# A change to a kernel

A Trainium2 kernel in raw Bass. Each change is traced through the code before it is run; then its result is given, and at the end why.

## The inputs

From the reference program:

~~~python
D_MODEL = 1024
BATCH = 1
SEQ = 512
DEPTH = 1
CHUNK = 64
D_MIX = D_MODEL
D_GMLP = D_MIX // 2
GMLP_GROUPS = 4
GMLP_GROUP_DIM = D_GMLP // GMLP_GROUPS
GMLP_BLOCK = 128
D_SB = D_MIX - D_GMLP
SB_HEADS = 8
SB_HEAD_DIM = D_SB // SB_HEADS
SB_QBLOCK = 128
N_EXPERTS = 64
TOP_K = 8
N_GROUPS = 8
TOPK_GROUPS = 4
D_EXPERT = D_MODEL // 4
D_SHARED = D_EXPERT
ROUTED_SCALE = 2.5
EPS = 1e-6
D_IN = 2 * D_GMLP + 3 * D_SB
kernel_name = 'hybrid_gmlp_stickbreak_moe_block'
_drawn_inputs = setup_inputs
def setup_inputs(seed: int = 0) -> dict:
    key = jax.random.key(seed)
    ks = jax.random.split(key, 24)
    n = lambda k, shape, s: jax.random.normal(k, shape, jnp.float32) * s
    L, D, E, F = DEPTH, D_MODEL, N_EXPERTS, D_EXPERT
    return {
        'x': n(ks[0], (BATCH, SEQ, D), 1.0),
        'c': n(ks[1], (BATCH, D), 1.0),
        'w_ada': n(ks[2], (L, D, 6 * D), 0.5 * D ** -0.5),
        'b_ada': n(ks[3], (L, 6 * D), 0.02),
        'g_pre_mix': 1.0 + n(ks[4], (L, D), 0.02),
        'w_in': n(ks[5], (L, D, D_IN), D ** -0.5),
        'ln_sgu_g': 1.0 + n(ks[6], (L, D_GMLP), 0.02),
        'ln_sgu_b': n(ks[7], (L, D_GMLP), 0.02),
        'w_spatial': n(ks[8], (L, GMLP_GROUPS, GMLP_BLOCK, GMLP_BLOCK), GMLP_BLOCK ** -0.5),
        'b_spatial': 1.0 + n(ks[9], (L, GMLP_GROUPS, GMLP_BLOCK), 0.1),
        'g_branch': 1.0 + n(ks[10], (L, D_MIX), 0.02),
        'w_out': n(ks[11], (L, D_MIX, D), D_MIX ** -0.5),
        'g_post_mix': 1.0 + n(ks[12], (L, D), 0.02),
        'g_pre_ffn': 1.0 + n(ks[13], (L, D), 0.02),
        'w_router': n(ks[14], (L, D, E), D ** -0.5),
        'router_bias': n(ks[15], (L, E), 0.01),
        'w_gate': n(ks[16], (L, E, D, F), D ** -0.5),
        'w_up': n(ks[17], (L, E, D, F), D ** -0.5),
        'w_down': n(ks[18], (L, E, F, D), F ** -0.5),
        'ws_gate': n(ks[19], (L, D, D_SHARED), D ** -0.5),
        'ws_up': n(ks[20], (L, D, D_SHARED), D ** -0.5),
        'ws_down': n(ks[21], (L, D_SHARED, D), D_SHARED ** -0.5),
        'g_post_ffn': 1.0 + n(ks[22], (L, D), 0.02),
    }
def setup_inputs(seed=0):
    import zlib
    import numpy as np
    out = dict(_drawn_inputs(seed))
    spreads = {}
    factors = {'g_pre_mix': 3.143,
     'ln_sgu_g': 6.824,
     'ln_sgu_b': 7.047,
     'g_branch': 4.027,
     'g_post_mix': 3.784,
     'g_post_ffn': 8.0}
    for name, (base, spread) in spreads.items():
        noise = np.random.default_rng([zlib.crc32(name.encode()), seed]).standard_normal(out[name].shape)
        drawn = base * np.exp(spread * noise) if base else spread * noise
        out[name] = __import__('jax').numpy.asarray(drawn.astype(out[name].dtype))
    for name, factor in factors.items():
        out[name] = (out[name] * factor).astype(out[name].dtype)
    return out
~~~

## The kernel

This version passes the check below. Parts that the changes do not touch are left out, as marked.

~~~python
from contextlib import ExitStack
import concourse.bass as bass
from concourse import mybir
F32 = mybir.dt.float32
F32R = mybir.dt.float32r
BF16 = mybir.dt.bfloat16
I32 = mybir.dt.int32
U32 = mybir.dt.uint32
ALU = mybir.AluOpType
ACT = mybir.ActivationFunctionType
AX_X = mybir.AxisListType.X
P = 128
D = 1024
# ... lines 14 to 19 stand in the diff
HD = 64
CHUNK = 64
E = 64
# ... lines 23 to 26 left out
F = 256
KF = F // P
# ... lines 29 to 32 left out
BANK = 512
OVER = TOPK * T // P
# ... lines 35 to 38 left out
def block_kernel(nc, x, c, w_ada, b_ada, g_pre_mix, w_in, ln_sgu_g, ln_sgu_b, w_spatial, b_spatial,
                 g_branch, w_out, g_post_mix, g_pre_ffn, w_router, router_bias, w_gate, w_up,
                 w_down, ws_gate, ws_up, ws_down, g_post_ffn, out):
    with ExitStack() as ctx:
        def sem(name):
            return ctx.enter_context(nc.semaphore(name))
        base = 16512
        def at(name, shape, dt, off):
            return nc.alloc_sbuf_tensor_at(name, shape, dt, offset=base + off)
        KB = 1024
# ... lines 49 to 51 left out
        yall = at("yall", [P, TT, 9, D], F32, 0)
        ada = at("ada", [P, 2, 2, D], F32, 0)
        acc = at("acc", [P, 2, D], F32, 16 * KB)
# ... lines 55 to 64 stand in the diff
        vv = at("vv", [P, TT, 512], F32, 128 * KB)
        wsd = at("wsd", [P, KF, D], F32, 40 * KB)
        ga1 = at("ga1", [P, D], F32, 136 * KB)
        a2 = at("a2", [P, D], F32, 140 * KB)
        wo = at("wo", [P, KD, D], F32, 48 * KB)
        beta = at("beta", [P, 2, 1280], F32, 32 * KB)
        rest = at("rest", [P, 2, 1280], F32, 80 * KB)
        wsgu = at("wsgu", [P, 2, KD, F], F32, 80 * KB)
        xs = at("xs", [P, TT, D], F32, 144 * KB)
# ... lines 74 to 82 stand in the diff
        ysb = at("ysb", [P, D], F32, 172 * KB)
        b2 = at("b2", [P, D], F32, 176 * KB)
        ga2 = at("ga2", [P, D], F32, 180 * KB)
# ... lines 86 to 110 left out
        wsp = at("wsp", [P, GROUPS, P], F32, small0 + 1280)
        wspt = at("wspt", [P, GROUPS, P], F32, small0 + 3328)
# ... lines 113 to 126 left out
        sc_col = small("sc_col", [P, KD], F32)
        a1c = small("a1c", [P, KD], F32)
        b1c = small("b1c", [P, KD], F32)
# ... lines 130 to 132 left out
        gb = small("gb", [P, KD], F32)
        bsp = small("bsp", [P, GROUPS], F32)
        rb = small("rb", [P, E], F32)
        wr = at("wr", [P, KD, E], F32, 36 * KB)
        stat = small("stat", [P, 6, TT], F32)
        var = small("var", [P, 6, TT], F32)
        root = small("root", [P, 6, TT], F32)
        rs = small("rs", [P, 6, TT], F32)
        nt = small("nt", [P, TT], F32)
# ... lines 142 to 169 left out
        ps = ctx.enter_context(nc.psum_tensor("ps", [P, 8 * BANK], F32))
        def bank(b, n=1):
            return ps[:, b * BANK:(b + n) * BANK]
        h_rows = nc.dram_tensor("h_rows", [T, D], F32, kind="Internal").ap()
        y_rows = nc.dram_tensor("y_rows", [9 * T, D], F32, kind="Internal").ap()
        c_in = sem("c_in")
        x_in = [sem(f"x_in{t}") for t in range(TT)]
        vec_in = sem("vec_in")
# ... lines 178 to 184 stand in the diff
        wr_in = sem("wr_in")
        const_ok = sem("const_ok")
        pool_step = sem("pool_step")
# ... lines 188 to 196 left out
        acc_ok = sem("acc_ok")
        mod_mm = sem("mod_mm")
        row_ok = sem("row_ok")
        ab_ok = sem("ab_ok")
        h1_tr = sem("h1_tr")
        h1_act = sem("h1_act")
        h1_dve = sem("h1_dve")
        wsp_tr = sem("wsp_tr")
        wsp_ok = sem("wsp_ok")
        proj_mm = sem("proj_mm")
        proj_ev = sem("proj_ev")
        vmean_ok = sem("vmean_ok")
        vn_ok = sem("vn_ok")
        mixed_mm = sem("mixed_mm")
        og_ok = sem("og_ok")
        og_tr = sem("og_tr")
        og_ev = sem("og_ev")
# ... lines 214 to 220 left out
        o_ev = sem("o_ev")
# ... lines 222 to 227 left out
        h2_out = [sem(f"h2_out{s}") for s in range(2)]
# ... lines 229 to 279 left out
        win_v = w_in.rearrange("(p k) n -> p k n", k=KD)
        wo_v = w_out.rearrange("(k p) n -> p k n", p=P)
        wg_v = w_gate.rearrange("e (p k) f -> e p (k f)", k=KD)
        wu_v = w_up.rearrange("e (p k) f -> e p (k f)", k=KD)
        wd_v = w_down.rearrange("e (p k) n -> e p (k n)", k=KF)
# ... lines 285 to 293 stand in the diff
        AOFF = {j: ZOFF[TT - 1 - j] for j in range(TT)}
        AW = {j: T - P * j for j in range(TT)}
        ST_X, ST_VS, ST_V, ST_G, ST_S, ST_O = range(6)
# ... lines 297 to 299 left out
            return tile[:, bass.ds(slot, 1), piece, c0:c1].rearrange("p s f -> p (s f)")
        def pair_out(ac, A, ct):
            ac.wait_ge(o_mm, 2 * ct + 2)
# ... lines 303 to 309 stand in the diff
            sp.dma_start(c_col[:, :], c.rearrange("(p k) -> p k", k=KD)).then_inc(c_in, 16)
            for t in range(TT):
                sp.dma_start(xs[:, t, :], x[t * P:(t + 1) * P, :]).then_inc(x_in[t], 16)
            for n in range(4 * len(CHUNKS)):
# ... lines 314 to 330 stand in the diff
            def load(e, slot, sems, before):
                for p_ in range(3):
                    before(p_)
                    load_piece(e, slot, sems, p_)
            def freed(n):
                sp.wait_ge(hi_ok, n)
                sp.wait_ge(lo_dve, n)
                sp.wait_ge(lo_pool, n)
# ... lines 339 to 341 left out
            for t in range(TT):
                sp.wait_ge(h2_ok, t + 1)
                sp.dma_start(h_rows[t * P:(t + 1) * P, :], h2p[:, t % 2].rearrange("p k q -> p (k q)"))\
                  .then_inc(h2_out[t % 2], 16)
            sp.wait_ge(lg_mm, 1)
            load_piece(1, 1, w_in_sem[1], 1)
            for t in range(TT):
                sp.wait_ge(sdn_ev, t + 1)
                sp.dma_start(y_rows[8 * T + t * P:8 * T + (t + 1) * P, :], ysh[:, t % 2, :])\
                  .then_inc(ysh_out[t % 2], 16)
            load_piece(1, 1, w_in_sem[1], 2)
            with sp.Fori(1, E // 2) as i:
                for s in range(2):
                    load(i * 2 + s, s, w_in_sem[s], lambda p_: freed(i * 6 + (3 * s - 5 + p_)))
            sp.wait_ge(over_ok, 1)
# ... lines 357 to 361 left out
            sp.wait_ge(scattered, n * 16 + 16 * E)
            for t in range(TT):
                if t == 0:
                    sp.wait_ge(ysh_out[0], 16 * TT // 2)
                    sp.wait_ge(ysh_out[1], 16 * TT // 2)
                sp.dma_start(yall[:, t], y_v[t]).then_inc(y_in[t], 16)
            for t in range(TT):
                sp.wait_ge(out_ok, t + 1)
                sp.dma_start(out[t * P:(t + 1) * P, :], xs[:, t, :]).then_inc(out_done, 16)
            sp.wait_ge(out_done, 16 * TT)
        @block.gpsimd
        def _(gp):
            step = [0]
            def then(ins):
                step[0] += 1
                ins.then_inc(pool_step, 1)
                gp.wait_ge(pool_step, step[0])
            last_row, last_routed = gp.to_reg(T - 1), gp.to_reg(TOPK * T - 1)
            def pick(tile, op, fill, pattern, mult, base_=0):
                return gp.affine_select(out=tile, in_=tile, compare_op=op, fill=fill, base=base_,
                                        pattern=pattern, channel_multiplier=mult)
# ... lines 383 to 391 left out
            pick(ident[:, :], ALU.not_equal, 1.0, [[-1, P]], 1)
            pick(identb[:, :], ALU.not_equal, 1.0, [[-1, P]], 1)
# ... lines 394 to 408 stand in the diff
            ins.then_inc(restart_ok, 1)
            for k in range(0, KD, 4):
# ... lines 411 to 424 left out
            gp.sem_inc(const_ok, 1)
            def gather(b):
                gp.wait_ge(idx_ok, b + 1)
                gp.sem_inc(gather_go, 1)
# ... lines 429 to 431 left out
            def scatter(b):
                gp.wait_ge(y_ok, b + 1)
                gp.wait_ge(idxs_ok, b + 1)
                gp.sem_inc(scatter_go, 1)
# ... lines 436 to 453 left out
            gp.wait_ge(h2_out[0], 16 * TT // 2)
            gp.wait_ge(h2_out[1], 16 * TT // 2)
# ... lines 456 to 472 left out
            gp.sem_inc(fill_ok, 1)
# ... lines 474 to 483 left out
        def _(ac):
            A = nc.scalar.activation
            step = [0]
            def then(ins):
                step[0] += 1
                ins.then_inc(a_step, 1)
                ac.wait_ge(a_step, step[0])
            def load(dst, src):
                ac.dma_start(dst, src).then_inc(vec_in, 16)
# ... lines 493 to 495 left out
            load(wsp[:, :, :], w_spatial.rearrange("g i j -> i g j"))
            with nc.allow_non_contiguous_dma(reason="two short vectors by column"):
                load(gb[:, :], g_branch.rearrange("(k p) -> p k", p=P))
                load(bsp[:, :], b_spatial.rearrange("g i -> i g"))
            load(lng[:, :], ln_sgu_g.partition_broadcast(P))
            load(lnb[:, :], ln_sgu_b.partition_broadcast(P))
            load(ga1[:, :], b_ada[GA1 * D:(GA1 + 1) * D].partition_broadcast(P))
            load(a2[:, :], b_ada[SC2 * D:(SC2 + 1) * D].partition_broadcast(P))
            load(b2[:, :], b_ada[SH2 * D:(SH2 + 1) * D].partition_broadcast(P))
            load(ga2[:, :], b_ada[GA2 * D:(GA2 + 1) * D].partition_broadcast(P))
# ... lines 506 to 508 left out
            A(sc_col[:, :], c_col[:, :], ACT.Silu).then_inc(sc_ok, 1)
            roots = [0]
            def take_root(st, c0=0, c1=TT):
                roots[0] += 1
                ac.wait_ge(var_ok, roots[0])
                A(root[:, st, c0:c1], var[:, st, c0:c1], ACT.Sqrt).then_inc(root_ok, 1)
            for t in range(TT):
                ac.wait_ge(x_in[t], 16)
# ... lines 517 to 555 stand in the diff
                    if h >= 2:
                        ac.wait_ge(att_tr, h - 1)
                    A(beta[:, h % 2], ps[:, 0:1280], ACT.Sigmoid).then_inc(beta_ok, 1)
                    A(rest[:, h % 2], ps[:, 0:1280], ACT.Sigmoid, scale=-1.0).then_inc(beta_ok, 1)
                if h >= 1:
# ... lines 561 to 564 left out
                    A(at_sb[:, g % 2, :], ps[:, 3 * BANK:3 * BANK + 1280], ACT.Copy).then_inc(a_ok, 1)
                if h >= 3 and h % 2 == 1:
                    pair_out(ac, A, (h - 3) // 2)
            pair_out(ac, A, 3)
            take_root(ST_X)
            def shared_silu(t):
# ... lines 571 to 573 left out
                A(sg[:, :], bank(SH_BANK[t])[:, 0:F], ACT.Silu).then_inc(ssg_ok, 1)
            def shared_evac(t):
# ... lines 576 to 578 left out
                A(sht[:, t % 2], bank(6)[:, 0:F].rearrange("p (k q) -> p k q", k=KF), ACT.Copy)\
                    .then_inc(sat_ev, 1)
            def shared_rows(t):
# ... lines 582 to 584 left out
                A(ysh[:, t % 2, :], bank(4, 2), ACT.Copy).then_inc(sdn_ev, 1)
            def high(b, wslot, rslot, piece, landed):
                ac.wait_ge(*landed)
                A(part(whi, wslot, piece, 0, 2048), raw[:, rslot, piece, :], ACT.Copy).then_inc(hi_ok, 1)
            for t in range(TT):
# ... lines 590 to 596 left out
                A(o_sb[:, t % 2, :], pa, ACT.Copy, scale=rs[:, ST_G, t:t + 1]).then_inc(wo_a, 1)
                ac.wait_ge(wo_o, t + 1)
                A(junk[:, :], o_sb[:, t % 2, :], ACT.Square, accum_out=stat[:, ST_S, t:t + 1]).then_inc(sumsq, 1)
                take_root(ST_S, t, t + 1)
                ac.wait_ge(wo_x, t + 1)
                A(junk[:, :], xs[:, t, :], ACT.Square, accum_out=stat[:, ST_O, t:t + 1]).then_inc(sumsq, 1)
# ... lines 603 to 624 left out
            def silu(b):
                ac.wait_ge(gu_mm, b + 1)
                A(sg[:, :], bank(2)[:, 0:F], ACT.Silu).then_inc(silu_ok, 1)
            def ht_high(b):
                ac.wait_ge(ht_tr, b + 1)
                A(hthi[:, :, :], bank(0, 2).rearrange("p (k q) -> p k q", k=KD), ACT.Copy).then_inc(hthi_ok, 1)
            def y_out(b):
                ac.wait_ge(scattered, b * 16)
                A(ysb[:, :], bank(4, 2), ACT.Copy).then_inc(y_ok, 1)
            def one(b, wslot, rslot, landed, first):
# ... lines 635 to 637 left out
                if first >= 1:
                    if first == 1:
                        ac.wait_ge(gu_mm, b)
                        A(sg[:, :], bank(2)[:, 0:F], ACT.Silu).then_inc(silu_ok, 1)
# ... lines 642 to 651 left out
                if first == 2:
                    A(ysb[:, :], bank(4, 2), ACT.Copy).then_inc(y_ok, 1)
# ... lines 654 to 674 left out
            for t in range(TT):
                ac.wait_ge(ysum_ok, t + 1)
                A(junk[:, :], yall[:, t, 0, :], ACT.Square, accum_out=stat[:, ST_S, t:t + 1]).then_inc(sumsq, 1)
                take_root(ST_S, t, t + 1)
        @block.tensor
        def _(pe):
            mm = pe.matmul
            def transpose(o, i):
                return pe.transpose(o, i, ident[:, :])
            pe.wait_ge(const_ok, 1)
# ... lines 685 to 711 stand in the diff
                    pe.wait_ge(row_ok, ch - 2)
                for hf in range(2):
# ... lines 714 to 748 stand in the diff
                    pe.wait_ge(beta_ok, 2 * h)
                for t in (3, 2, 0, 1):
                    mm(ps[:, ZOFF[t]:ZOFF[t] + ZW[t]], qt[r0:r0 + HD, ct, t * P:(t + 1) * P],
                       kt[r0:r0 + HD, ct, 0:ZW[t]], start=(t != 0), stop=True, skip_group_check=True)
                for t in (3, 2, 0, 1):
                    o = ZOFF[t] + P * t
                    ins = mm(ps[:, o:o + P], identb[:, :], negmask[:, :], start=False, stop=True,
                             skip_group_check=True)
                ins.then_inc(z_mm, 1)
            def weights_tr(h):
# ... lines 759 to 761 left out
                for t in range(TT):
                    for j in range(t + 1):
                        o = 3 * BANK + AOFF[j] + P * (t - j)
                        i = ZOFF[t] + P * j
                        ins = transpose(ps[:, o:o + P], beta[:, h % 2, i:i + P])
                ins.then_inc(att_tr, 1)
            def values_mm(h):
                r0, ct = HD * (h % 2), h // 2
                pe.wait_ge(a_ok, h + 1)
                if h % 2 == 0 and h >= 2:
                    pe.wait_ge(o_ev, ct)
# ... lines 773 to 777 left out
            def squares_mm(ct):
                pe.wait_ge(o_ev, ct + 1)
                for t in range(TT):
                    ins = mm(ps[:, 7 * BANK + 4 * t + ct:7 * BANK + 4 * t + ct + 1], sq[:, t * P:(t + 1) * P],
# ... lines 782 to 793 left out
            def out_proj(t):
                b0 = (t % 2) * 4
# ... lines 796 to 799 left out
                if t >= 2:
                    pe.wait_ge(h2_ev, t - 1)
# ... lines 802 to 808 stand in the diff
                pe.wait_ge(h2_ok, t + 1)
                for k in range(KD):
                    ins = transpose(ps[:, (t % 2) * 4 * BANK + k * P:(t % 2) * 4 * BANK + (k + 1) * P],
                                    h2p[:, t % 2, k, :])
                ins.then_inc(h2_tr, 1)
            def router(t):
                pe.wait_ge(h2_ev, t + 1)
                for k in range(KD):
                    ins = mm(ps[:, 2 * BANK + t * E:2 * BANK + (t + 1) * E], h2t[:, k, t * P:(t + 1) * P],
# ... lines 818 to 820 left out
            def shared_up(t):
                if t == 3:
                    pe.wait_ge(sact_ok, 1)
                for k in range(KD):
                    ins = mm(bank(SH_BANK[t]), h2t[:, k, t * P:(t + 1) * P], wsgu[:, :, k, :],
                             start=(k == 0), stop=(k == KD - 1))
                ins.then_inc(sgu_mm, 1)
            def shared_tr(t):
# ... lines 829 to 831 left out
                for k in range(KF):
                    ins = transpose(bank(6)[:, k * P:(k + 1) * P], act_s[:, k, :])
# ... lines 834 to 958 left out
        def _(v):
            V = nc.vector
            step = [0]
            def then(ins):
                step[0] += 1
                ins.then_inc(v_step, 1)
                v.wait_ge(v_step, step[0])
            sums = [0]
            vars_ = [0]
            def factor(st, width, c0=0, c1=TT, src=None, wait=True):
                if wait:
                    sums[0] += 1
                    v.wait_ge(sumsq, sums[0])
                vv_, rr, r = var[:, st, c0:c1], root[:, st, c0:c1], rs[:, st, c0:c1]
                V.tensor_scalar(vv_, stat[:, st, c0:c1] if src is None else src, 1.0 / width, EPS,
                                ALU.mult, ALU.add).then_inc(var_ok, 1)
                vars_[0] += 1
                v.wait_ge(root_ok, vars_[0])
                then(V.reciprocal(r, rr))
                then(V.tensor_tensor(nt[:, c0:c1], r, r, ALU.mult))
                then(V.tensor_tensor(nt[:, c0:c1], nt[:, c0:c1], vv_, ALU.mult))
                then(V.tensor_scalar(nt[:, c0:c1], nt[:, c0:c1], -0.5, 1.5, ALU.mult, ALU.add))
                then(V.tensor_tensor(r, r, nt[:, c0:c1], ALU.mult))
            factor(ST_X, D)
            for t in range(TT):
                V.tensor_scalar(z1[:, t].rearrange("p k q -> p q k"),
# ... lines 985 to 1027 stand in the diff
                    ins = V.scalar_tensor_tensor(out=dst[:, :], in0=bank(6, 2), scalar=1.0, in1=dst[:, :],
                                                 op0=ALU.add, op1=ALU.add)
                else:
                    ins = V.tensor_tensor(dst[:, :], bank(6, 2), dst[:, :], ALU.add)
                if gain:
                    then(ins)
# ... lines 1034 to 1064 stand in the diff
            for h in range(HEADS):
                v.wait_ge(beta_ok, 2 * h + 2)
                then(V.tensor_tensor_scan(rest[:, h % 2, ::-1], rest[:, h % 2, ::-1], restart[:, ::-1], 1.0,
                                          ALU.mult, ALU.max))
                V.tensor_tensor(beta[:, h % 2, 0:1279], beta[:, h % 2, 0:1279], rest[:, h % 2, 1:1280], ALU.mult)\
                    .then_inc(att_ok, 1)
            v.wait_ge(ss_mm, 4)
            then(V.tensor_reduce(stat[:, ST_X, :],
                                 ps[:, 7 * BANK:7 * BANK + 16].rearrange("p (t c) -> p t c", t=TT), AX_X, ALU.add))
            factor(ST_X, DG, wait=False)
            v.sem_inc(rs_sb_ok, 1)
            for t in range(TT):
                o = o_sb[:, t % 2, :]
                pb = ps[:, ((t % 2) * 4 + 2) * BANK:((t % 2) * 4 + 4) * BANK]
                v.wait_ge(wo_a, t + 1)
                V.scalar_tensor_tensor(out=o, in0=pb, scalar=rs[:, ST_X, t:t + 1], in1=o,
                                       op0=ALU.mult, op1=ALU.add).then_inc(wo_o, 1)
                factor(ST_S, D, t, t + 1)
                then(V.scalar_tensor_tensor(out=o, in0=o, scalar=rs[:, ST_S, t:t + 1], in1=ga1[:, :],
                                            op0=ALU.mult, op1=ALU.mult))
                V.tensor_tensor(xs[:, t, :], xs[:, t, :], o, ALU.add).then_inc(wo_x, 1)
                factor(ST_O, D, t, t + 1)
                then(V.scalar_tensor_tensor(out=o, in0=xs[:, t, :], scalar=rs[:, ST_O, t:t + 1], in1=a2[:, :],
                                            op0=ALU.mult, op1=ALU.mult))
                if t >= 2:
                    v.wait_ge(h2_out[t % 2], 16)
                    v.wait_ge(h2_tr, t - 1)
                V.tensor_tensor(h2p[:, t % 2].rearrange("p k q -> p q k"),
                                o.rearrange("p (q k) -> p q k", k=KD),
                                b2[:, :].rearrange("p (q k) -> p q k", k=KD), ALU.add).then_inc(h2_ok, 1)
            def shared_act(t):
# ... lines 1096 to 1098 left out
                V.tensor_tensor(act_s[:, :, :].rearrange("p k q -> p q k"),
                                bank(SH_BANK[t])[:, F:2 * F].rearrange("p (q k) -> p q k", k=KF),
                                sg[:, :].rearrange("p (q k) -> p q k", k=KF), ALU.mult).then_inc(sact_ok, 1)
# ... lines 1102 to 1170 left out
            def over_select():
# ... lines 1172 to 1180 left out
                V.tensor_scalar(jm[:, :], jm[:, :], -float(P), None, ALU.mult).then_inc(selx_ok, 1)
            def over_tables():
                v.wait_ge(over_mm, 1)
                V.tensor_copy(offs[:, :], ps[:, 6 * BANK + 128:6 * BANK + 128 + OVER])
                V.tensor_copy(eid[:, :], ps[0:1, 6 * BANK + 64:6 * BANK + 64 + OVER]).then_inc(over_ok, 1)
# ... lines 1186 to 1190 left out
            def onehot(b):
                src = vtab[:, :, b, :] if isinstance(b, int) else \
# ... lines 1193 to 1198 left out
            def tables(b):
# ... lines 1200 to 1214 left out
                v.sem_inc(idx_ok, 1)
            def low(b, wslot, rslot, piece):
                v.wait_ge(hi_ok, b * 3 + (piece + 1))
                c1 = 2048 - POOL_K * 256
                V.tensor_tensor(part(wlo, wslot, piece, 0, c1), raw[:, rslot, piece, 0:c1],
                                part(whi, wslot, piece, 0, c1).bitcast(F32), ALU.subtract).then_inc(lo_dve, 1)
            def times_up(b):
                v.wait_ge(silu_ok, b + 1)
                V.scalar_tensor_tensor(out=act_s[:, :, :].rearrange("p k q -> p q k"),
                                       in0=sg[:, :].rearrange("p (q k) -> p q k", k=KF), scalar=col(gater, b),
                                       in1=bank(2)[:, F:2 * F].rearrange("p (q k) -> p q k", k=KF),
                                       op0=ALU.mult, op1=ALU.mult).then_inc(act_ok, 1)
            def ht_low(b):
                v.wait_ge(hthi_ok, b + 1)
                V.tensor_tensor(htlo[:, :, :], bank(0, 2).rearrange("p (k q) -> p k q", k=KD),
                                hthi[:, :, :].bitcast(F32), ALU.subtract).then_inc(htlo_ok, 1)
            def acts_split(b):
                v.wait_ge(at_tr, b + 1)
                src = bank(3)[:, 0:F].rearrange("p (k q) -> p k q", k=KF)
                V.tensor_copy(acthi[:, :, :], src).then_inc(acthi_ok, 1)
                v.wait_ge(acthi_ok, b + 1)
                V.tensor_tensor(actlo[:, :, :], src, acthi[:, :, :].bitcast(F32), ALU.subtract).then_inc(actlo_ok, 1)
# ... lines 1237 to 1240 left out
            def one(b, wslot, rslot, first):
# ... lines 1242 to 1248 left out
                low(b, wslot, rslot, 2)
                if first >= 1:
                    acts_split(b - 1)
# ... lines 1252 to 1257 stand in the diff
            shared_act(3)
            one(0, 0, 0, 0)
            over_count()
# ... lines 1261 to 1277 left out
            for t in range(TT):
                v.wait_ge(y_in[t], 16)
                for r in range(1, 9):
                    ins = V.tensor_tensor(yall[:, t, 0, :], yall[:, t, 0, :], yall[:, t, r, :], ALU.add)
# ... lines 1282 to 1285 left out
                V.tensor_tensor(xs[:, t, :], xs[:, t, :], yall[:, t, 0, :], ALU.add).then_inc(out_ok, 1)
# ... lines 1287 to 1306 left out
~~~

## The check

Each version is built for the chip and then run in the instruction-level simulator with its race detector on. The run must end, and the outputs must be finite and agree with the reference within bounds. A version can fail by a data race, a semaphore race, a deadlock, NaN or inf, wrong values, a read of memory that it has not written, or a refusal by the build. The simulator fills memory that was never written with NaN and refuses most reads of bytes that still belong to an earlier tile. The race detector takes semaphore waits and drains, with what follows from them, as order. Queue order serves between TensorE's matmuls and transposes, except in the row-tile case below; on another engine it does not order a compute instruction's write after an earlier compute instruction's read, whatever the distance. It also counts as data races, when nothing orders them, two engines on one PSUM bank and 32-partition quadrant, reads included; two matmuls from different row tiles of one tiling mode into one bank and quadrant; and two Pool instructions in which different Q7 cores both read or both write the same 16 partitions, the cores being counted from each operand's start partition. A wait on an engine's compute instruction covers its earlier compute instructions. Most reads of SBUF or PSUM bytes last written under another tensor's name are refused, padding included.

## Change 1, to the kernel above

~~~diff
--- before.py
+++ after.py
@@ -14,6 +14,7 @@
 T = 512
 TT = T // P
 KD = D // P
+KH = KD // 2
 DG = 512
 GROUPS = 4
 HEADS = 8
@@ -55,10 +56,14 @@
         grow = at("grow", [P, D], F32, 24 * KB)
         lng = at("lng", [P, DG], F32, 28 * KB)
         lnb = at("lnb", [P, DG], F32, 30 * KB)
-        win3 = at("win3", [P, KD, 512], F32, 32 * KB)
-        win012 = at("win012", [P, 3, KD, 512], F32, 48 * KB)
-        h1t = at("h1t", [P, KD, T], F32, 96 * KB)
-        mixt = at("mixt", [P, KD, T], F32, 96 * KB)
+        h1hi = at("h1hi", [P, KD, T], F32R, 32 * KB)
+        h1lo = at("h1lo", [P, KD, T], F32R, 96 * KB)
+        wraw = at("wraw", [P, 2, KH, 512], F32, 48 * KB)
+        wphi = at("wphi", [P, 2, KH, 512], F32R, 64 * KB)
+        wplo = at("wplo", [P, 2, KH, 512], F32R, 80 * KB)
+        h1f = at("h1f", [P, 2, T], F32, 188 * KB)
+        mixg = at("mixg", [P, 4, T], F32, 168 * KB)
+        mixs = at("mixs", [P, 4, T], F32, 96 * KB)
         qt = at("qt", [P, 4, T], F32, 112 * KB)
         kt = at("kt", [P, 4, T], F32, 120 * KB)
         h2t = at("h2t", [P, KD, T], F32, 120 * KB)
@@ -74,9 +79,9 @@
         z1 = at("z1", [P, TT, KD, P], F32, 160 * KB)
         u_sb = at("u_sb", [P, TT, DG], F32, 160 * KB)
         v_sb = at("v_sb", [P, TT, DG], F32, 168 * KB)
-        sq = at("sq", [P, T], F32, 168 * KB)
+        sq = at("sq", [P, T], F32, 104 * KB)
         o_sb = at("o_sb", [P, 2, D], F32, 160 * KB)
-        h2p = at("h2p", [P, 2, KD, P], F32, 168 * KB)
+        h2p = at("h2p", [P, 2, KD, P], F32, 112 * KB)
         hg = at("hg", [P, KD, P], F32, 160 * KB)
         hthi = at("hthi", [P, KD, P], F32R, 164 * KB)
         htlo = at("htlo", [P, KD, P], F32R, 168 * KB)
@@ -178,7 +183,10 @@
         grow_in = sem("grow_in")
         ada_in = [sem(f"ada_in{s}") for s in range(2)]
         ada_used = sem("ada_used")
-        win_in = [sem(f"win_in{i}") for i in range(5)]
+        win_in = [sem(f"win_in{s}") for s in range(2)]
+        wphi_ok = sem("wphi_ok")
+        wplo_dve = sem("wplo_dve")
+        wplo_pool = sem("wplo_pool")
         wo_in = sem("wo_in")
         wsgu_in = sem("wsgu_in")
         wsd_in = sem("wsd_in")
@@ -285,9 +293,9 @@
         y_v = y_rows.rearrange("(r t p) n -> t p r n", r=9, p=P)
         SC1, SH1, GA1, SC2, SH2, GA2 = 1, 0, 2, 4, 3, 5
         CHUNKS = [SC1, SH1, GA1, SC2, SH2, GA2]
-        COLG = [2 * DG, 2 * DG + 512, 2 * DG + 1024, DG, 0]
-        def win_tile(i):
-            return win3 if i == 3 else win012[:, (0 if i == 4 else i)]
+        COLG = [DG, 0, 2 * DG, 2 * DG + 512, 2 * DG + 1024]
+        PIECES = 2 * len(COLG)
+        H1_BANK = [0, 1, 2, 3, 4, 5, 6, 4]
         SH_BANK = [3, 0, 1, 3]
         ZOFF = {3: 0, 2: 512, 0: 896, 1: 1024}
         ZW = {t: P * (t + 1) for t in range(TT)}
@@ -303,7 +311,7 @@
             if ct >= 1:
                 ac.wait_ge(ss_mm, ct)
             A(sq[:, :], bank(6), ACT.Square)
-            A(mixt[:, 4 + ct, :], bank(6), ACT.Copy, scale=gb[:, 4 + ct:5 + ct]).then_inc(o_ev, 1)
+            A(mixs[:, ct, :], bank(6), ACT.Copy, scale=gb[:, 4 + ct:5 + ct]).then_inc(o_ev, 1)
         block = ctx.enter_context(nc.Block())
         @block.sync
         def _(sp):
@@ -314,17 +322,17 @@
                 g, q = CHUNKS[n // 4], n % 4
                 if n >= 2:
                     sp.wait_ge(ada_used, n - 1)
-                if n == 12:
+                if n == 16:
                     sp.wait_ge(row_ok, 1)
                     sp.dma_start(grow[:, :], g_pre_ffn.partition_broadcast(P)).then_inc(grow_in, 16)
-                if n == 20:
-                    sp.wait_ge(row_ok, 3)
+                if n == 21:
+                    sp.wait_ge(row_ok, 2)
                     sp.dma_start(grow[:, :], g_post_ffn.partition_broadcast(P)).then_inc(grow_in, 16)
                 sp.dma_start(ada[:, n % 2, :, :], ada_v[:, 2 * q:2 * q + 2, g * D:(g + 1) * D])\
                   .then_inc(ada_in[n % 2], 16)
             sp.wait_ge(row_ok, 4)
             sp.wait_ge(vn_ok, 1)
-            sp.wait_ge(proj_mm, 20)
+            sp.wait_ge(proj_mm, 4 * PIECES)
             def load_piece(e, slot, sems, p_):
                 sp.dma_start(raw[:, slot, p_, :], (wg_v, wu_v, wd_v)[p_][bass.ds(e, 1)].rearrange("e p f -> p (e f)"))\
                   .then_inc(sems[p_], 16)
@@ -394,15 +402,23 @@
             pick(negmask[:, :], ALU.is_gt, NEG, [[-1, P]], 1)
             then(pick(ustrb[:, :], ALU.is_gt, 0.0, [[1, P]], -1))
             gp.sem_inc(const_ok, 1)
-            for i in range(5):
-                if i == 0:
-                    gp.wait_ge(ada_used, 5)
-                if i == 4:
-                    gp.wait_ge(proj_mm, 4)
-                dst = win_tile(i)
-                gp.dma_start(dst[:, :, :] if i == 3 else dst, win_v[:, :, COLG[i]:COLG[i] + 512])\
-                  .then_inc(win_in[i], 16)
-            gp.wait_ge(proj_mm, 20)
+            for i in range(PIECES + 1):
+                if i < PIECES:
+                    if i == 0:
+                        gp.wait_ge(ada_used, 6)
+                    if i >= 2:
+                        gp.wait_ge(wphi_ok, i - 1)
+                        gp.wait_ge(wplo_dve, i - 1)
+                        gp.wait_ge(wplo_pool, i - 1)
+                    g, h = i // 2, i % 2
+                    gp.dma_start(wraw[:, i % 2], win_v[:, KH * h:KH * (h + 1), COLG[g]:COLG[g] + 512])\
+                      .then_inc(win_in[i % 2], 16)
+                if i >= 1:
+                    j = i - 1
+                    gp.wait_ge(wphi_ok, j + 1)
+                    gp.tensor_tensor(wplo[:, j % 2, KH // 2:], wraw[:, j % 2, KH // 2:],
+                                     wphi[:, j % 2, KH // 2:].bitcast(F32), ALU.subtract).then_inc(wplo_pool, 1)
+            gp.wait_ge(proj_mm, 4 * PIECES)
             then(gp.memset(restart[:, :], 0.0))
             for t in range(TT):
                 ins = gp.memset(restart[:, ZOFF[t] + ZW[t] - 1:ZOFF[t] + ZW[t]], 1.0)
@@ -517,39 +533,65 @@
                 ins = A(junk[:, :], xs[:, t, :], ACT.Square, accum_out=stat[:, ST_X, t:t + 1])
                 ins.then_inc(sumsq, 1) if t == TT - 1 else then(ins)
             take_root(ST_X)
+            def piece_high(i):
+                ac.wait_ge(win_in[i % 2], 16 * (i // 2 + 1))
+                if i >= 2:
+                    ac.wait_ge(proj_mm, 4 * (i - 1))
+                A(wphi[:, i % 2], wraw[:, i % 2], ACT.Copy).then_inc(wphi_ok, 1)
             ac.wait_ge(ab_ok, 1)
-            for k in range(0, KD, 2):
+            for k in range(KD):
                 ac.wait_ge(h1_tr, k + 1)
-                A(h1t[:, k, :], bank(k % 6), ACT.Identity, bias=b1c[:, k:k + 1], scale=a1c[:, k:k + 1])\
+                if k >= 2:
+                    ac.wait_ge(h1_dve, k - 1)
+                A(h1f[:, k % 2], bank(H1_BANK[k]), ACT.Identity, bias=b1c[:, k:k + 1], scale=a1c[:, k:k + 1])\
                     .then_inc(h1_act, 1)
-            for n in range(20):
-                ac.wait_ge(proj_mm, n + 1)
-                src = bank(n % 4)
-                if n < 4:
-                    A(qt[:, n, :], src, ACT.Copy, scale=HD ** -0.5).then_inc(proj_ev, 1)
-                elif n < 8:
-                    A(kt[:, n - 4, :], src, ACT.Copy).then_inc(proj_ev, 1)
-                elif n < 12:
-                    A(vv[:, n - 8, :], src, ACT.Copy).then_inc(proj_ev, 1)
-                elif n < 16:
-                    t = n - 12
-                    A(v_sb[:, t, :], src, ACT.Gelu_apprx_tanh, accum_out=stat[:, ST_VS, t:t + 1])\
-                        .then_inc(proj_ev, 1)
-                else:
-                    A(u_sb[:, n - 16, :], src, ACT.Gelu_apprx_tanh).then_inc(proj_ev, 1)
+                if k == KH - 1:
+                    piece_high(0)
+            def evacuate(g):
+                for m in range(4):
+                    ac.wait_ge(proj_mm, 8 * g + 4 + m + 1)
+                    src = bank(m)
+                    if g == 0:
+                        ins = A(v_sb[:, m, :], src, ACT.Gelu_apprx_tanh, accum_out=stat[:, ST_VS, m:m + 1])
+                    elif g == 1:
+                        ins = A(u_sb[:, m, :], src, ACT.Gelu_apprx_tanh)
+                    elif g == 2:
+                        ins = A(qt[:, m, :], src, ACT.Copy, scale=HD ** -0.5)
+                    elif g == 3:
+                        ins = A(kt[:, m, :], src, ACT.Copy)
+                    else:
+                        ins = A(vv[:, m, :], src, ACT.Copy)
+                    ins.then_inc(proj_ev, 1)
+            def gated_out(k):
+                ac.wait_ge(og_tr, k + 1)
+                A(mixg[:, k, :], bank(4 + k % 2), ACT.Copy, scale=gb[:, k:k + 1]).then_inc(og_ev, 1)
+            piece_high(1)
+            piece_high(2)
+            evacuate(0)
+            piece_high(3)
+            piece_high(4)
             ac.wait_ge(vmean_ok, 1)
             for t in range(TT):
                 ins = A(junk[:, 0:DG], v_sb[:, t, :], ACT.Square, accum_out=stat[:, ST_V, t:t + 1])
                 ins.then_inc(sumsq, 1) if t == TT - 1 else then(ins)
             take_root(ST_V)
-            ac.wait_ge(og_ok, GROUPS)
+            evacuate(1)
+            piece_high(5)
+            piece_high(6)
+            evacuate(2)
+            piece_high(7)
+            piece_high(8)
+            evacuate(3)
+            gated_out(0)
+            gated_out(1)
+            piece_high(9)
+            gated_out(2)
+            gated_out(3)
             for t in range(TT):
                 ins = A(junk[:, 0:DG], u_sb[:, t, :], ACT.Square, accum_out=stat[:, ST_G, t:t + 1])
                 ins.then_inc(sumsq, 1) if t == TT - 1 else then(ins)
             take_root(ST_G)
-            for k in range(4):
-                ac.wait_ge(og_tr, k + 1)
-                A(mixt[:, k, :], bank(4 + k), ACT.Copy, scale=gb[:, k:k + 1]).then_inc(og_ev, 1)
+            evacuate(4)
             for h in range(HEADS + 1):
                 if h < HEADS:
                     ac.wait_ge(z_mm, h + 1)
@@ -685,27 +727,19 @@
             pe.wait_ge(z_ok, TT)
             def h1_transposes(k):
                 for t in range(TT):
-                    ins = transpose(bank(k % 6)[:, t * P:(t + 1) * P], z1[:, t, k, :])
+                    ins = transpose(bank(H1_BANK[k])[:, t * P:(t + 1) * P], z1[:, t, k, :])
                 ins.then_inc(h1_tr, 1)
-            for k in range(6):
+            for k in range(KD - 1):
                 h1_transposes(k)
             for ch in range(2):
                 pe.wait_ge(acc_ok, ch + 1)
                 cols = acc[:, ch, :].rearrange("p (q k) -> p k q", k=KD)
                 for k in range(KD):
-                    ins = mm(ps[:, 6 * BANK + ch * KD + k:6 * BANK + ch * KD + k + 1], cols[:, k, :],
+                    ins = mm(ps[:, 7 * BANK + ch * KD + k:7 * BANK + ch * KD + k + 1], cols[:, k, :],
                              ones[:, 0:1], start=True, stop=True)
                 ins.then_inc(mod_mm, 1)
-            pe.wait_ge(h1_act, 1)
-            h1_transposes(6)
-            pe.wait_ge(h1_dve, 1)
-            h1_transposes(7)
-            pe.wait_ge(h1_act, 4)
-            pe.wait_ge(h1_dve, 4)
-            pe.wait_ge(vec_in, 16 * 13)
-            for g in range(GROUPS):
-                ins = transpose(bank(4)[:, g * P:(g + 1) * P], wsp[:, g, :])
-            ins.then_inc(wsp_tr, 1)
+            pe.wait_ge(h1_act, H1_BANK[KD - 1] + 1)
+            h1_transposes(KD - 1)
             def modulation_row(ch):
                 pe.wait_ge(acc_ok, ch + 1)
                 if ch > 2:
@@ -714,35 +748,70 @@
                     ins = mm(bank(6 + hf), ones[:, :], acc[:, ch % 2, hf * 512:(hf + 1) * 512],
                              start=True, stop=True)
                 ins.then_inc(mod_mm, 1)
-            for n in range(20):
-                g, m = n // 4, n % 4
-                if m == 0:
-                    pe.wait_ge(win_in[g], 16)
-                    if g >= 2:
-                        modulation_row(g)
-                if n >= 4:
-                    pe.wait_ge(proj_ev, n - 3)
-                w = win_tile(g)
-                for k in range(KD):
-                    wk = w[:, k, :]
-                    if g < 2:
-                        ins = mm(bank(m), wk[:, m * P:(m + 1) * P], h1t[:, k, :], start=(k == 0), stop=(k == KD - 1))
-                    else:
-                        ins = mm(bank(m), h1t[:, k, m * P:(m + 1) * P], wk, start=(k == 0), stop=(k == KD - 1))
-                ins.then_inc(proj_mm, 1)
-            modulation_row(5)
+            def project(i):
+                g, h = i // 2, i % 2
+                pe.wait_ge(wplo_dve, i + 1)
+                pe.wait_ge(wplo_pool, i + 1)
+                if i < 2:
+                    pe.wait_ge(h1_dve, KH * (i + 1))
+                for m in range(4):
+                    if h == 0 and g >= 1:
+                        pe.wait_ge(proj_ev, 4 * (g - 1) + m + 1)
+                    for k in range(KH):
+                        wh, wl = wphi[:, i % 2, k, :], wplo[:, i % 2, k, :]
+                        hh, hl = h1hi[:, KH * h + k, :], h1lo[:, KH * h + k, :]
+                        for n, (w, x_) in enumerate(((wh, hh), (wl, hh), (wh, hl))):
+                            if g in (2, 3):
+                                st, mv = w[:, m * P:(m + 1) * P], x_
+                            else:
+                                st, mv = x_[:, m * P:(m + 1) * P], w
+                            ins = mm(bank(m), st, mv, start=(h == 0 and k == 0 and n == 0),
+                                     stop=(h == 1 and k == KH - 1 and n == 2))
+                    ins.then_inc(proj_mm, 1)
+            def mix(g):
+                if g >= 2:
+                    pe.wait_ge(og_ok, g - 1)
+                mm(bank(4 + g % 2), wspt[:, g, :], v_sb[:, :, g * P:(g + 1) * P], start=True, stop=True)\
+                    .then_inc(mixed_mm, 1)
+            def gated_tr(k):
+                if k >= 2:
+                    pe.wait_ge(og_ev, k - 1)
+                for t in range(TT):
+                    ins = transpose(bank(4 + k % 2)[:, t * P:(t + 1) * P], u_sb[:, t, k * P:(k + 1) * P])
+                ins.then_inc(og_tr, 1)
+            project(0)
+            project(1)
+            pe.wait_ge(h1_act, KD)
+            pe.wait_ge(vec_in, 16 * 13)
+            for g in range(GROUPS):
+                ins = transpose(bank(4)[:, g * P:(g + 1) * P], wsp[:, g, :])
+            ins.then_inc(wsp_tr, 1)
+            project(2)
+            project(3)
+            modulation_row(2)
+            project(4)
+            project(5)
+            modulation_row(3)
             pe.wait_ge(wsp_ok, 1)
             pe.wait_ge(vn_ok, 1)
+            mix(0)
+            mix(1)
+            project(6)
+            mix(2)
+            mix(3)
+            project(7)
+            modulation_row(4)
+            pe.wait_ge(og_ok, GROUPS)
+            gated_tr(0)
+            gated_tr(1)
+            project(8)
+            gated_tr(2)
+            gated_tr(3)
+            project(9)
+            modulation_row(5)
             pe.wait_ge(proj_ev, 20)
-            for g in range(GROUPS):
-                mm(bank(g), wspt[:, g, :], v_sb[:, :, g * P:(g + 1) * P], start=True, stop=True).then_inc(mixed_mm, 1)
+            pe.wait_ge(og_ev, 4)
             pe.wait_ge(row_ok, 4)
-            pe.wait_ge(og_ok, GROUPS)
-            for k in range(4):
-                for t in range(TT):
-                    ins = transpose(bank(4 + k)[:, t * P:(t + 1) * P], u_sb[:, t, k * P:(k + 1) * P])
-                ins.then_inc(og_tr, 1)
-            pe.wait_ge(og_ev, 4)
             def scores_mm(h):
                 r0, ct = HD * (h % 2), h // 2
                 if h >= 1:
@@ -802,7 +871,7 @@
                 for br in range(2):
                     for hf in range(2):
                         for k in range(4):
-                            ins = mm(bank(b0 + 2 * br + hf), mixt[:, 4 * br + k, t * P:(t + 1) * P],
+                            ins = mm(bank(b0 + 2 * br + hf), (mixg, mixs)[br][:, k, t * P:(t + 1) * P],
                                      wo[:, 4 * br + k, hf * 512:(hf + 1) * 512], start=(k == 0), stop=(k == 3))
                 ins.then_inc(wo_mm, 1)
             def h2_transposes(t):
@@ -985,43 +1054,47 @@
                                 xs[:, t, :].rearrange("p (q k) -> p q k", k=KD), rs[:, ST_X, t:t + 1], None,
                                 ALU.mult).then_inc(z_ok, 1)
             v.wait_ge(sc_ok, 1)
-            def weigh(ch):
-                if ch >= 2:
+            def weigh_piece(n):
+                ch, q = n // 4, n % 4
+                if q == 0 and ch >= 2:
                     v.wait_ge(mod_mm, ch - 1)
-                for q in range(4):
-                    n = 4 * ch + q
-                    v.wait_ge(ada_in[n % 2], 16 * (n // 2 + 1))
-                    for r in range(2):
-                        k = 2 * q + r
-                        src = ada[:, n % 2, r, :]
-                        if k == 0:
-                            ins = V.tensor_scalar(acc[:, ch % 2, :], src, sc_col[:, 0:1], None, ALU.mult)
-                        else:
-                            ins = V.scalar_tensor_tensor(out=acc[:, ch % 2, :], in0=src, scalar=sc_col[:, k:k + 1],
-                                                         in1=acc[:, ch % 2, :], op0=ALU.mult, op1=ALU.add)
-                        if r == 0:
-                            then(ins)
-                        else:
-                            ins.then_inc(ada_used, 1)
-                            v.wait_ge(ada_used, n + 1)
-                v.sem_inc(acc_ok, 1)
-            weigh(0)
-            weigh(1)
+                v.wait_ge(ada_in[n % 2], 16 * (n // 2 + 1))
+                for r in range(2):
+                    k = 2 * q + r
+                    src = ada[:, n % 2, r, :]
+                    if k == 0:
+                        ins = V.tensor_scalar(acc[:, ch % 2, :], src, sc_col[:, 0:1], None, ALU.mult)
+                    else:
+                        ins = V.scalar_tensor_tensor(out=acc[:, ch % 2, :], in0=src, scalar=sc_col[:, k:k + 1],
+                                                     in1=acc[:, ch % 2, :], op0=ALU.mult, op1=ALU.add)
+                    if r == 0:
+                        then(ins)
+                    else:
+                        ins.then_inc(ada_used, 1)
+                        v.wait_ge(ada_used, n + 1)
+                if q == 3:
+                    v.sem_inc(acc_ok, 1)
+            for n in range(8):
+                weigh_piece(n)
             v.wait_ge(vec_in, 16 * 13)
             v.wait_ge(mod_mm, 2)
-            m = ps[:, 6 * BANK:6 * BANK + 2 * KD]
+            m = ps[:, 7 * BANK:7 * BANK + 2 * KD]
             then(V.scalar_tensor_tensor(out=a1c[:, :], in0=m[:, 0:KD], scalar=1.0, in1=bsc[:, :],
                                         op0=ALU.add, op1=ALU.add))
             then(V.tensor_tensor(a1c[:, :], a1c[:, :], gpm[:, :], ALU.mult))
             V.tensor_tensor(b1c[:, :], m[:, KD:2 * KD], bsh[:, :], ALU.add).then_inc(ab_ok, 1)
             v.wait_ge(ab_ok, 1)
-            for k in range(1, KD, 2):
-                v.wait_ge(h1_tr, k + 1)
-                V.tensor_scalar(h1t[:, k, :], bank(k % 6), a1c[:, k:k + 1], b1c[:, k:k + 1],
-                                ALU.mult, ALU.add).then_inc(h1_dve, 1)
-            v.wait_ge(wsp_tr, 1)
-            then(V.tensor_copy(wspt[:, :, :], bank(4).rearrange("p (g q) -> p g q", g=GROUPS)))
-            V.memset(wspt[CHUNK:P, :, 0:CHUNK], 0.0).then_inc(wsp_ok, 1)
+            def piece_low(i):
+                v.wait_ge(wphi_ok, i + 1)
+                V.tensor_tensor(wplo[:, i % 2, 0:KH // 2], wraw[:, i % 2, 0:KH // 2],
+                                wphi[:, i % 2, 0:KH // 2].bitcast(F32), ALU.subtract).then_inc(wplo_dve, 1)
+            for k in range(KD):
+                v.wait_ge(h1_act, k + 1)
+                then(V.tensor_copy(h1hi[:, k, :], h1f[:, k % 2]))
+                V.tensor_tensor(h1lo[:, k, :], h1f[:, k % 2], h1hi[:, k, :].bitcast(F32), ALU.subtract)\
+                    .then_inc(h1_dve, 1)
+                if k == KH - 1:
+                    piece_low(0)
             def mod_row(ch, dst, gain, plus_one):
                 v.wait_ge(mod_mm, ch + 1)
                 if plus_one:
@@ -1034,31 +1107,48 @@
                     v.wait_ge(grow_in, 16 * gain)
                     ins = V.tensor_tensor(dst[:, :], dst[:, :], grow[:, :], ALU.mult)
                 ins.then_inc(row_ok, 1)
-            weigh(2)
-            mod_row(2, ga1, 1, False)
-            weigh(3)
-            mod_row(3, a2, 2, True)
-            weigh(4)
-            mod_row(4, b2, 0, False)
-            v.wait_ge(proj_ev, 16)
-            then(V.tensor_scalar(nt[:, :], stat[:, ST_VS, :], -1.0 / DG, None, ALU.mult))
-            for t in range(TT):
-                ins = V.tensor_scalar(v_sb[:, t, :], v_sb[:, t, :], nt[:, t:t + 1], None, ALU.add)
-            ins.then_inc(vmean_ok, 1)
-            weigh(5)
-            factor(ST_V, DG)
-            for t in range(TT):
-                then(V.scalar_tensor_tensor(out=v_sb[:, t, :], in0=v_sb[:, t, :], scalar=rs[:, ST_V, t:t + 1],
-                                            in1=lng[:, :], op0=ALU.mult, op1=ALU.mult))
-                ins = V.tensor_tensor(v_sb[:, t, :], v_sb[:, t, :], lnb[:, :], ALU.add)
-                ins.then_inc(vn_ok, 1) if t == TT - 1 else then(ins)
-            mod_row(5, ga2, 3, False)
-            for g in range(GROUPS):
+            def gate(g):
                 v.wait_ge(mixed_mm, g + 1)
                 V.scalar_tensor_tensor(out=u_sb[:, :, g * P:(g + 1) * P],
-                                       in0=bank(g).rearrange("p (t q) -> p t q", t=TT), scalar=bsp[:, g:g + 1],
-                                       in1=u_sb[:, :, g * P:(g + 1) * P], op0=ALU.add, op1=ALU.mult)\
-                    .then_inc(og_ok, 1)
+                                       in0=bank(4 + g % 2).rearrange("p (t q) -> p t q", t=TT),
+                                       scalar=bsp[:, g:g + 1], in1=u_sb[:, :, g * P:(g + 1) * P],
+                                       op0=ALU.add, op1=ALU.mult).then_inc(og_ok, 1)
+            piece_low(1)
+            for i in range(2, PIECES):
+                if i == 5:
+                    mod_row(2, ga1, 1, False)
+                if i == 7:
+                    mod_row(3, a2, 2, True)
+                if i == 9:
+                    mod_row(4, b2, 0, False)
+                if i == 3:
+                    v.wait_ge(proj_ev, 4)
+                    then(V.tensor_scalar(nt[:, :], stat[:, ST_VS, :], -1.0 / DG, None, ALU.mult))
+                    for t in range(TT):
+                        ins = V.tensor_scalar(v_sb[:, t, :], v_sb[:, t, :], nt[:, t:t + 1], None, ALU.add)
+                    ins.then_inc(vmean_ok, 1)
+                if i == 7:
+                    gate(0)
+                    gate(1)
+                if i == 8:
+                    gate(2)
+                    gate(3)
+                piece_low(i)
+                weigh_piece(2 * i + 4)
+                weigh_piece(2 * i + 5)
+                if i == 3:
+                    v.wait_ge(wsp_tr, 1)
+                    then(V.tensor_copy(wspt[:, :, :], bank(4).rearrange("p (g q) -> p g q", g=GROUPS)))
+                    V.memset(wspt[CHUNK:P, :, 0:CHUNK], 0.0).then_inc(wsp_ok, 1)
+                if i == 4:
+                    factor(ST_V, DG)
+                    for t in range(TT):
+                        then(V.scalar_tensor_tensor(out=v_sb[:, t, :], in0=v_sb[:, t, :],
+                                                    scalar=rs[:, ST_V, t:t + 1], in1=lng[:, :],
+                                                    op0=ALU.mult, op1=ALU.mult))
+                        ins = V.tensor_tensor(v_sb[:, t, :], v_sb[:, t, :], lnb[:, :], ALU.add)
+                        ins.then_inc(vn_ok, 1) if t == TT - 1 else then(ins)
+            mod_row(5, ga2, 3, False)
             factor(ST_G, DG)
             v.sem_inc(rs_g_ok, 1)
             v.wait_ge(restart_ok, 1)
@@ -1252,6 +1342,8 @@
                 if first >= 2:
                     rows_of(b - 2)
             onehot(0)
+            for s in range(2):
+                v.wait_ge(h2_out[s], 16 * TT // 2)
             shared_act(2)
             tables(0)
             onehot(1)
~~~

### Trace

1. Hunks in order.
   - Constants: `KH` = 4.
   - SBUF map, in KB past base: `h1hi` 32-48, `wraw` 48-64, `wphi` 64-80, `wplo` 80-96, `h1lo` 96-112, `h1f` 188-192, `mixg` 168-176, `mixs` 96-104. `sq` moves to 104 and `h2p` to 112-120.
   - Semaphores: `win_in` 5 to 2, plus `wphi_ok`, `wplo_dve`, `wplo_pool`; the total is unchanged.
   - `COLG` reordered, `PIECES` = 10, `H1_BANK` added.
   - `pair_out` writes `mixs`.
   - SP: gain loads move to n = 16 and 21, and the final wait is on `proj_mm` 40.
   - Pool: ten half-tile loads, each with half of a subtraction.
   - ACT: `piece_high`, `evacuate`, `gated_out`.
   - PE: F32R three-product projection, mixing interleaved, modulation columns in bank 7.
   - `out_proj` operands change.
   - DVE: weighing by piece, `piece_low`, `gate`, and late waits on `h2_out`.

2. SBUF reuse.
   - `v_sb` (168-176) takes the place of `z1`. ACT has waited `h1_tr` 8 before `evacuate(0)`, so all `z1` reads are done.
   - `mixg` overwrites `v_sb`. `gated_out(0)` waits `og_tr` 1; PE issued that after `og_ok` 4, and `gate(3)` waits `mixed_mm` 4. Every read of `v_sb` has ended.
   - `mixs` and `sq` lie in `h1lo`, read last by `project(9)`. Attention starts after `proj_ev` 20, which follows it.
   - `beta` (32-42) and `rest` (80-90) reuse `h1hi` and `wplo` behind the same wait.
   - Other owners of 188-192 KB stand in left-out lines.

3. `h2p` at 112-120 follows `qt`. DVE writes it after `wo_a`, so PE finished the scores long before. Later its readers are PE and the `h_rows` store. DVE now waits both `h2_out` semaphores at 16 * 4 // 2 = 32 before `shared_act(2)`, and Pool already has the same waits. SP issues two stores per semaphore once `h2_ok` reaches 4, which DVE has already signalled, so there is no cycle. Which expert tile lies over 112 KB is in left-out lines.

4. Piece ring on Pool. Trips 0 and 1 load slots 0 and 1. Trip 2 waits `wphi_ok`, `wplo_dve` and `wplo_pool` at 1, which frees `wraw[0]` of all three readers. Trip 9 waits for 8, that is pieces up to 7, its own slot's predecessor. Trip 10 only subtracts piece 9. Could one `win_in` count two loads in flight? Load i+2 waits `wphi_ok` i+1, and ACT gave that after `win_in[i % 2]` reached 16*(i//2+1). The two never overlap, so neither can fill the other's count, which is what the Trainium skill's DMA page warns of when two DMAs in flight share a semaphore that is waited at 16·(k+1).

5. `wphi` and `wplo` reuse. `piece_high(i)` waits `proj_mm` 4*(i-1), so `project(i-2)` has finished. That projection itself waited `wplo_dve` and `wplo_pool` at i-1, so both subtractions that read the old `wphi` have ended too. The new `wplo` is written after `wphi_ok` i+1, hence after the same matmuls. DVE fills k 0-1 and Pool k 2-3, together all four. Both outputs are F32R in SBUF, and Pool touches no PSUM.

6. First-phase PSUM. k = 0..6 sit in banks 0-6 and the modulation columns in bank 7. k = 7 reuses bank 4 after `h1_act` 5, which is k = 4's read.
   - `project(0)` writes banks 0-3 after `h1_dve` 4, which implies `h1_act` 4.
   - The `wsp` transposes enter bank 4 after `h1_act` 8.
   - `modulation_row(2)` needs bank 7 free of DVE's read of `m`. It waits `acc_ok` 3, raised in piece n = 11, after DVE waited `ab_ok`. Bank 6 was freed by `h1_act` 8.

7. `h1f` ring. ACT for k waits `h1_dve` k-1, so index k-2 was consumed; DVE increments on the subtraction, after the copy was waited for. ACT runs `piece_high(0)` between k = 3 and 4, and needs load 0, which needs `ada_used` 6 out of the eight initial pieces. DVE waits for `wphi_ok` 1 only after `h1_dve` 4. k = 5 needs exactly that 4, and k = 7 needs `h1_tr` 8, which PE gives after `h1_act` 5. No cycle closes here.

8. Projection indices. `win_v` splits rows as (p k), and `z1` was rearranged by the same (q k), so `h1hi[:, KH*h+k]` matches weight row k of half h. Groups 2 and 3 (q, k) have weight columns stationary; the others have tokens stationary. Columns DG, 0, 1024, 1536, 2048 agree with `evacuate`'s v, u, q, k, vv. Each bank gets its start flag once, at h = 0, k = 0, n = 0, and stop at h = 1. Between the halves only banks 4-7 are written, so, by the Trainium skill's PSUM page, no other start clears the bits of banks 0-3. The omitted lo*lo product is second order.

9. Deadlock walk, middle.
   - `project(2)` needs `wplo` 3 and `proj_ev` 1-4; `evacuate(0)` comes after `piece_high(2)`, which needs only `proj_mm` 4.
   - DVE i = 3 waits `proj_ev` 4, then `wphi_ok` 4, given after `proj_mm` 8, then `wsp_tr`, which PE issues before `project(2)`.
   - `piece_high(4)` needs `proj_mm` 12, from `project(2)`.
   - ACT then sums the squares, and DVE's `factor(ST_V)` at i = 4 answers with `var_ok`. PE's `project(3)` needs `wplo` 4, already issued at i = 3.

10. Deadlock walk, late.
   - i = 5: `mod_row(2)` needs `mod_mm` 3, PE after `project(3)`; `acc_ok` 3 came at i = 3.
   - i = 7: `mod_row(3)` needs `mod_mm` 4 after `project(5)`, whose `wplo` 6 is from i = 5. The gates need `mixed_mm` 1 and 2, issued before `project(6)`.
   - `piece_high(8)` needs `proj_mm` 28 from `project(6)`, whose `wplo` 7 came at i = 6.
   - i = 8: `gate(2)` and `gate(3)` need the mixes after `project(6)`, which wait `og_ok` 1 and 2 from i = 7.
   - `gated_tr(2)` needs `og_ev` 1, given before `piece_high(9)`.
   - i = 9: `mod_row(4)` needs `mod_mm` 5, whose `acc_ok` 5 came at i = 7. Then `piece_low(9)` releases `project(9)`.
   - Finally `mod_row(5)` precedes `factor(ST_G)`; PE reaches `modulation_row(5)` without waiting for ACT's `evacuate(4)`, so ACT's stall in `take_root` is released.

11. SP gains. n = 16 waits `row_ok` 1, set at i = 5; DVE first needs piece 16 at i = 6. n = 21 waits `row_ok` 2, set at the start of i = 7; pieces 20 and 21 are needed at i = 8. `mod_row(3)` reads the second gain and `mod_row(4)` reads none, so waiting for 2 instead of 3 frees `grow` correctly.

12. Races on shared tiles. Is `u_sb` ordered from ACT to `gate(0)`? PE waited `proj_ev` 8 in `project(4)` before `mix(0)`, and the gate waits `mixed_mm` 1, so yes. `nt`, read by the mean step, is rewritten in `factor(ST_V)` after `sumsq`, which ACT raised behind `vmean_ok`. ACT's earlier read of `v_sb` precedes its own `mixg` write through `sumsq`, `vn_ok`, mixing, `og_ok` and `og_tr`; queue order is not needed. Banks 4 and 5 pass from `gate` to the next `mix` by `og_ok` g-1 and to `gated_tr` by `og_ok` 4, and from `gated_out` to the next `gated_tr` by `og_ev` k-1 and to attention by `og_ev` 4.

13. Weighing. `acc[0]` is rewritten for ch 2 after `mod_mm` 1, for ch 4 after `mod_mm` 3, and `acc[1]` for ch 5 after `mod_mm` 4; each is the modulation two chunks back. Banks 6 and 7 are reused after `row_ok` ch-2, the preceding row's evacuation.

14. No fault follows from the printed lines. The riskiest new access is `wphi`'s overwrite by `piece_high`, closed by `ac.wait_ge(proj_mm, 4 * (i - 1))` with the PE's waits on both `wplo` semaphores. What remains open is the unseen owners of 188-192 and 112-120 KB. The forecast is a pass.

Verdict before the run: it passes the check (chance of passing: 77 in 100).

### Result

The version passed the check.

## Why change 1 passed

A near version failed with a data race:

~~~text
PsumBankConflict: PSUM bank conflict (core 0): PE WRITE(ps) and the earlier Activation READ(ps) both use PSUM bank 0, partitions 0-31, and nothing orders them: the earlier instruction is Activation instruction #28 and engine PE is only synchronized with Activation instructions through #25.
Prior Instruction I-799 : ACT Activation wait:S[h1_dve]>=5 out=[dt.float32@h1f_63_set:[[1024, 128], [1, 512]]] in=[dt.float32@ps_set:[[4096, 128], [1, 512]], dt.float32@b1c_123_set+6:[[8, 128], [1, 1]], dt.float32@a1c_122_set+6:[[8, 128], [1, 1]], 0] func=ActivationFunctionType.Identity  update:S[h1_act]++1
[cut]
~~~

From that version to this one (the hunks that bear on the fault; one other is left out):

~~~diff
--- before.py
+++ after.py
@@ -296,4 +296,5 @@
         COLG = [DG, 0, 2 * DG, 2 * DG + 512, 2 * DG + 1024]
         PIECES = 2 * len(COLG)
+        H1_BANK = [0, 1, 2, 3, 4, 5, 6, 4]
         SH_BANK = [3, 0, 1, 3]
         ZOFF = {3: 0, 2: 512, 0: 896, 1: 1024}
@@ -543,5 +544,5 @@
                 if k >= 2:
                     ac.wait_ge(h1_dve, k - 1)
-                A(h1f[:, k % 2], bank(k % 6), ACT.Identity, bias=b1c[:, k:k + 1], scale=a1c[:, k:k + 1])\
+                A(h1f[:, k % 2], bank(H1_BANK[k]), ACT.Identity, bias=b1c[:, k:k + 1], scale=a1c[:, k:k + 1])\
                     .then_inc(h1_act, 1)
                 if k == KH - 1:
@@ -727,7 +728,7 @@
             def h1_transposes(k):
                 for t in range(TT):
-                    ins = transpose(bank(k % 6)[:, t * P:(t + 1) * P], z1[:, t, k, :])
+                    ins = transpose(bank(H1_BANK[k])[:, t * P:(t + 1) * P], z1[:, t, k, :])
                 ins.then_inc(h1_tr, 1)
-            for k in range(6):
+            for k in range(KD - 1):
                 h1_transposes(k)
             for ch in range(2):
@@ -735,11 +736,9 @@
                 cols = acc[:, ch, :].rearrange("p (q k) -> p k q", k=KD)
                 for k in range(KD):
-                    ins = mm(ps[:, 6 * BANK + ch * KD + k:6 * BANK + ch * KD + k + 1], cols[:, k, :],
+                    ins = mm(ps[:, 7 * BANK + ch * KD + k:7 * BANK + ch * KD + k + 1], cols[:, k, :],
                              ones[:, 0:1], start=True, stop=True)
                 ins.then_inc(mod_mm, 1)
-            pe.wait_ge(h1_act, 1)
-            h1_transposes(6)
-            pe.wait_ge(h1_act, 2)
-            h1_transposes(7)
+            pe.wait_ge(h1_act, H1_BANK[KD - 1] + 1)
+            h1_transposes(KD - 1)
             def modulation_row(ch):
                 pe.wait_ge(acc_ok, ch + 1)
@@ -1080,5 +1079,5 @@
             v.wait_ge(vec_in, 16 * 13)
             v.wait_ge(mod_mm, 2)
-            m = ps[:, 6 * BANK:6 * BANK + 2 * KD]
+            m = ps[:, 7 * BANK:7 * BANK + 2 * KD]
             then(V.scalar_tensor_tensor(out=a1c[:, :], in0=m[:, 0:KD], scalar=1.0, in1=bsc[:, :],
                                         op0=ALU.add, op1=ALU.add))
~~~

The easiest place to break is PSUM as the h1 phase hands over to the projection. `project(0)` starts on banks 0-3 after `pe.wait_ge(h1_dve, KH * (i + 1))`, that is `h1_dve` 4, and the `wplo` waits for piece 0, which cover the ACT reads for k = 0 to 3; the `h1_act` 5 that PE waited for before k = 7's transposes adds k = 4, and nothing covers k = 5 to 7. `H1_BANK = [0, 1, 2, 3, 4, 5, 6, 4]` places only the reads for k = 0 to 3, all covered, in banks 0-3. The reads for k = 4 to 7 fall in banks 4, 5, 6 and 4, which the first two projections never write.

The near version used `bank(k % 6)`, so k = 6 and k = 7 returned to banks 0 and 1. Its message shows an ACT read waiting on `S[h1_dve]>=5` with bias and scale offset +6. That is k = 6 in bank 0, Activation #28. PE was synchronized only through #25, by count `piece_high(0)`. The PE write is likely `project(0)`'s first matmul; the message does not name it.

Moving k = 6 to bank 6 requires the modulation columns to move to bank 7, for PE's write and DVE's `m` alike. k = 7 enters bank 4 after `h1_act` 5, which covers k = 4's read.

The deciding rule, two engines unordered on one bank and quadrant, comes from the message and the Trainium skill's PSUM page.

The trace in hindsight. The forecast was right. Step 6 decided it: "`project(0)` writes banks 0-3 after `h1_dve` 4, which implies `h1_act` 4" is the ordering the near version's late reads escaped.

Step 9 is false where `piece_high(2)` "needs only `proj_mm` 4": it also waits `win_in[0]` at 32. That load needs `wphi_ok`, `wplo_dve` and `wplo_pool` at 1, all reached earlier, so no cycle appears.

Steps 2 and 3 left the owners of 188-192 KB and 112-120 KB to left-out lines; the simulator pass settles that no fault of the checked kinds arose there. Behaviour on a chip was not run.

To carry over. When a projection starts while part of its input is still being read out of PSUM, check that every bank it writes held only slices its starting wait covers, recounting the bank of each late slice.
